# A change to a kernel

A Trainium2 kernel in raw Bass. Each change is traced through the code before it is run; then its result is given, and at the end why.

## The inputs

From the reference program:

~~~python
D_MODEL = 1024
BATCH = 1
SEQ = 512
DEPTH = 2
GRID_W = 64
CTX_LEN = 256
HEAD_DIM = 64
NA_HEADS = 4
NA_ROWS = 8
NA_COLS = 16
MLA_HEADS = 4
MLA_Q_LORA = 256
MLA_KV_LORA = 192
MLA_NOPE = 64
MLA_ROPE = 32
MLA_V = 64
SG_GROUPS = 4
SG_CHUNK = 128
SG_WIDTH = 256
GQA_HEADS = 4
GQA_KV_HEADS = 2
N_BRANCH = 4
BRANCH_WIDTH = 256
FFN_DIM = 2816
CONV_WIDTH = 3
Q_BLOCK = 128
ROPE_THETA = 10000.0
EPS = 1e-6
NEG_INF = -1e30
NA_IN = 3 * NA_HEADS * HEAD_DIM
MLA_IN = MLA_Q_LORA + MLA_KV_LORA + MLA_ROPE
SG_IN = 2 * SG_WIDTH
GQA_IN = (GQA_HEADS + 2 * GQA_KV_HEADS) * HEAD_DIM
IN_WIDTH = NA_IN + MLA_IN + SG_IN + GQA_IN
kernel_name = "hybrid_natten_mla_gmlp_gqa_diffusion_block"
~~~

The reference program's inputs, by name, type and shape:

~~~text
x: float32 [1, 512, 1024]
c: float32 [1, 1024]
ctx: float32 [1, 256, 1024]
c_ctx: float32 [1024]
w_ada: float32 [2, 1024, 6144]
b_ada: float32 [2, 6144]
w_in: float32 [2, 1024, 2272]
na_q_norm: float32 [2, 64]
na_k_norm: float32 [2, 64]
na_rpb: float32 [2, 4, 15, 31]
mla_cq_norm: float32 [2, 256]
mla_ckv_norm: float32 [2, 192]
mla_w_uq: float32 [2, 256, 384]
mla_w_ukv: float32 [2, 192, 512]
mla_q_norm: float32 [2, 96]
mla_k_norm: float32 [2, 96]
sg_v_norm: float32 [2, 256]
sg_w_s: float32 [2, 4, 128, 128]
sg_b_s: float32 [2, 4, 128]
gqa_q_norm: float32 [2, 64]
gqa_k_norm: float32 [2, 64]
w_branch: float32 [2, 4, 256, 1024]
w_gate: float32 [2, 4, 1024, 1024]
b_gate: float32 [2, 4, 1024]
w_out: float32 [2, 1024, 1024]
w_up: float32 [2, 1024, 5632]
conv_w: float32 [2, 3, 5632]
conv_b: float32 [2, 5632]
w_down: float32 [2, 2816, 1024]
~~~

## The kernel

This version passes the check below. Parts that the changes do not touch are left out, as marked.

~~~python
from contextlib import ExitStack
import concourse.bass as bass
from concourse import mybir
F32 = mybir.dt.float32
F32R = mybir.dt.float32r
ALU = mybir.AluOpType
ACT = mybir.ActivationFunctionType
AX = mybir.AxisListType
P = 128
D = 1024
KT = D // P
SEQ, CTX = 512, 256
T = SEQ + CTX
DEPTH = 2
GRID_W = 64
HD = 64
NHEAD = 4
FFN_T = 22
GROUPS = (8, 8, 6)
NBR = 4
BW = KT * P
MLA_K = 96
EPS = 1e-6
NAW = 896
NA_WIN = ((0, 256, 0), (0, 384, 256), (128, 384, 256), (256, 256, 640))
B_MLA, B_NA, B_GS = 6, 6, 9
B_IN = B_MLA + B_NA + B_GS
B_MERGE = KT * (NBR + 1)
B_LAYER = B_IN + B_MERGE + KT + 2 * FFN_T + KT * len(GROUPS)
N_BLOCKS = DEPTH * B_LAYER
ADA_T = 6 * KT
ADA_1 = 2 * KT
C_NAQ, C_NAK, C_GQ, C_GK, C_MQ, C_MK, C_CQ, C_CKV, C_MK2, C_BG = 0, 1, 2, 3, 4, 5, 6, 8, 10, 11
C_W0, C_W1, C_W2, C_CB = (C_BG + NBR * KT + 2 * FFN_T * i for i in range(4))
N_PAR = C_CB + 2 * FFN_T
M_ONE, M_256, M_192, M_64, M_MLA, M_ID = range(6)
SH1, SC1, G1, SH2, SC2, G2 = (KT * i for i in range(6))
PH_ADA, PH_NORM1, PH_MLA, PH_NA, PH_GS, PH_SG, PH_MERGE, PH_OUT, PH_NORM2, PH_FFN = 0, 1, 2, 4, 6, 8, 9, 10, 11, 12
PHASES = PH_FFN + 2 * len(GROUPS)
ROT_MLA = [(i // 16) * 16 + (i + 8) % 16 for i in range(32)]
ROT_GQA = [(i + 16) % 32 for i in range(32)]
SIGNALS = """
# ... lines 43 to 52 left out
    def __init__(self):
        self.v = {}
    def __getitem__(self, name):
        return self.v.get(name, 0)
    def advance(self, **counts):
        for name, n in counts.items():
            self.v[name] = self.v.get(name, 0) + n
def width(l):
    return T if l < DEPTH - 1 else SEQ
def mod_tiles(l):
    return (ADA_T, 2) if l < DEPTH - 1 else (ADA_T - ADA_1, 1)
def segs(w):
    return [(0, SEQ), (SEQ, CTX)] if w == T else [(0, SEQ)]
# ... lines 66 to 76 left out
                out.append((h, SEQ + j * P, [(SEQ, CTX)], None))
    return out
class Item:
    def __init__(self, to, src, rows, w, gain, idx=0, rope=None, z=None):
        self.to, self.src, self.rows, self.w, self.gain, self.idx, self.rope = to, src, rows, w, gain, idx, rope
        self.z = len(src) if z is None else z
def items(kind, l):
    w = width(l)
    if kind == "mla":
        return ([Item("cq", [(0, 0, P, M_256), (1, 0, P, M_256)], (0, P), w, C_CQ),
                 Item("ckv", [(2, 0, P, M_192), (3, 0, HD, M_192)], (0, P), T, C_CKV),
                 Item("kr", [(3, 64, 96, M_MLA)], (64, 96), T, C_MK, rope=2)]
                + [Item("mq", [(4 + h, 0, P, M_MLA)], (0, P), w, C_MQ, h, rope=2) for h in range(NHEAD)]
                + [Item("mk", [(8 + h, 0, P, M_64)], (0, P), T, C_MK2, 2 * h, z=2) for h in range(NHEAD // 2)])
    if kind == "na":
        return ([Item("nq", [(t, 0, P, M_64)], (0, P), w, C_NAQ, t, z=len(segs(w))) for t in range(2)]
                + [Item("nk", [(2 + t, 0, P, M_64)], (0, P), T, C_NAK, t, z=2) for t in range(2)])
    return ([Item("gq", [(t, 0, P, M_64)], (0, P), w, C_GQ, t, rope=0) for t in range(2)]
            + [Item("gk", [(2, 0, P, M_64)], (0, P), T, C_GK, 0, rope=0)])
def tile_widths(kind, l):
    w = width(l)
    return {"mla": [w, w, T, T] + [w] * 4 + [T] * 2, "na": [w, w, T, T], "gs": [w, w, T]}[kind]
def events(kind):
    g, s = (lambda t: ("gemm", t)), (lambda i: ("stat", i))
    if kind == "mla":
        return [g(0), g(1), g(2), s(0), g(3), g(4), s(1), s(2), g(5), s(3), g(6), s(4), g(7), s(5), g(8), s(6),
                g(9), s(7), s(8)]
    if kind == "na":
        return [g(0), g(1), s(0), g(2), s(1), g(3), s(2), s(3)]
    return [g(0), g(1), s(0), g(2), s(1), s(2)]
def block_of(kind, t):
    if kind == "mla" and t >= 4:
        return (4, t == 7) if t < 8 else (5, False)
    return t, True
def in_counts(kind, l):
    its = items(kind, l)
    n_rope = sum(i.rope is not None for i in its)
    return dict(sq=sum(len(i.src) for i in its), ss=len(its), y0=len(its), y_sq=len(its), newton=2 * len(its),
                in_zn=sum(i.z for i in its), in_hi=4 * (kind == "mla"), in_lo=4 * (kind == "mla"),
                rope_shuf=n_rope, rope_step=3 * n_rope, kr_copy=3 * (kind == "mla"),
                sub_gemm=5 * (kind == "mla"), h_perm=2 * KT * (kind == "na"), tok_copy=2 if kind == "gs" else 1, sg_u=2 * (kind == "gs"))
def att_counts(kind, l):
    ts = tasks(kind, l)
    n = len(ts)
    return dict(scores=n, s_max=n, s_nm=n, s_exp=n, s_rinv=n, s_norm=n, s_tr=n, s_pt=n, s_pv=n, s_hi=n, s_lo=n,
                s_tab=sum(t[3] is not None for t in ts))
def norm_counts(own_squares):
    return dict(sq=KT, ss=KT if own_squares else 1, y0=1, y_sq=1, newton=2, norm_u=KT, norm_v=KT, norm_hi=KT, norm_lo=KT)
MERGE_COUNTS = dict(sub_gemm=3 * KT, br_copy=NBR * KT, gate_sig=NBR * KT, gate_mul=NBR * KT,
                    gate_add=(NBR - 1) * KT, y_hi=KT, y_lo=KT)
def up_counts(w, n):
    return dict(up_lin=2 * n, up_tap=(2 * len(segs(w)) - 1) * 2 * n, up_conv=2 * n, up_act=n, up_mul=n, up_hi=n,
                up_lo=n)
def hybrid_backbone_kernel(nc, x_in, cc_in, cb_in, w_ada, w_mod, w_all, par, sg_gain, sg_ws, sg_bs, bias_na, mask_na,
                           adab_in, mats_in, rope_in, out):
    x_spill = nc.dram_tensor("x_spill", (P, KT * T), F32, kind="Internal").ap()
    es = ExitStack()
    with es:
        def sb(name, shape, dt=F32):
            return es.enter_context(nc.sbuf_tensor(name, shape, dt))
        def sem(name):
            return es.enter_context(nc.semaphore(name))
        XY = sb("XY", [P, KT * T])
# ... lines 140 to 143 left out
        RA = sb("RA", [P, 7680])
        TM = sb("TM", [P, 5, T])
        PAR, MOD = sb("PAR", [P, N_PAR]), sb("MOD", [P, 2, ADA_T + ADA_1])
        CC, ADAB = sb("CC", [P, KT, 2]), sb("ADAB", [P, DEPTH * ADA_T])
        SGG, SGW, SGB = sb("SGG", [P, 256]), sb("SGW", [P, NHEAD, P]), sb("SGB", [P, 2, P])
        MT = sb("MT", [P, 6, P])
        ROPE = sb("ROPE", [P, 4, SEQ])
        SM = sb("SM", [P, 64])
        PS = es.enter_context(nc.psum_tensor("PS", [P, 4096], F32))
        X3 = XY[:, :].rearrange("p (k t) -> p k t", k=KT)
        TAB = XY[:, 0:NHEAD * NAW].rearrange("p (h n) -> p h n", h=NHEAD)
        MASK = XY[:, NHEAD * NAW:(NHEAD + 1) * NAW]
        PB = [XY[:, 3584 + T * i:3584 + T * (i + 1)] for i in range(2)]
        PT = [XY[:, 5120:5120 + T], TM[:, 0, :]]
        SQ = [TM[:, 0, :], TM[:, 1, :]]
        Y0 = [TM[:, 2, :], XY[:, 4480:4480 + T]]
        RT = [TM[:, 3, :], XY[:, 4480 + T:4480 + 2 * T]]
        TT = TM[:, 4, :]
        def ra(at, a, b):
            return RA[:, at:at + a * b].rearrange("p (a b) -> p a b", a=a)
        MQ, MK, MV = ra(0, 4, T), ra(3072, 4, T), ra(6144, 6, 256)
        NQ, NK, NV = ra(0, 2, T), ra(1536, 2, T), ra(3072, 6, 256)
        GQ, GK, GV = ra(0, 2, T), ra(1536, 1, T), ra(2304, 6, P)
        SV, SU = ra(3072, 6, 256), ra(4608, 2, T)
        BR, SIG = ra(0, NBR, T), ra(3072, 2, T)
        UA, UG = ra(0, 2, T), ra(1536, 2, T)
        SHIFT_W = [RA[:, BW * i:BW * (i + 1)] for i in range(2)]
        SCALE_W, SCALE_P = [RA[:, 2560:2560 + BW], RA[:, 4608:4608 + BW]], RA[:, 2560 + BW:2560 + 2 * BW]
        TMF = TM[:, :, :].rearrange("p a t -> p (a t)")
        MOD_W = [RA[:, 4608:4608 + BW], TMF[:, 0:BW]]
        CB = [RA[:, 6656:6656 + BW], RA[:, 5632:5632 + BW]]
        MOD_P, MOD_ACC = TMF[:, BW:2 * BW], TMF[:, 2 * BW:2 * BW + 24]
        BANKS = PS[:, 0:6 * 512].rearrange("p (b n) -> p b n", b=6)
        def pair(i, w=T):
            return PS[:, 1024 * i:1024 * i + w]
        def bank(i):
            return PS[:, 512 * i:512 * i + 512]
        def colmajor(ap):
            return ap.rearrange("p (c r) -> p r c", c=GRID_W)
        def rowmajor(ap):
            return ap.rearrange("p (r c) -> p r c", c=GRID_W)
        EPSB = SM[:, 63:64]
        def hcm(f, k):
            if k < 6:
                return f[:, 4:8, :].rearrange("p a t -> p (a t)")[:, SEQ * k:SEQ * (k + 1)]
            return f[:, 0:2, :].rearrange("p a t -> p (a t)")[:, SEQ * (k - 6):SEQ * (k - 5)]
        def f_store(f, ft, o0, q0, kind):
            if kind == "na" and q0 < SEQ:
                return f[o0:o0 + HD, ft, 0:SEQ].rearrange("p (r c) -> p c r", c=GRID_W)[:, q0 // 8:q0 // 8 + 16, :]
            return f[o0:o0 + HD, ft, q0:q0 + P]
        def ps_out(j, o0, q0, kind):
            o = bank(6 + j % 2)[o0:o0 + HD, 0:P]
            return o.rearrange("p (c r) -> p c r", r=8) if kind == "na" and q0 < SEQ else o
        def operands(kind, h):
            if kind == "mla":
                return MQ[0:MLA_K, h, :], MK[0:MLA_K, h, :], MV, HD * h, HD * (h % 2), 2 + h // 2
            r = HD * (h % 2)
            if kind == "na":
                return NQ[r:r + HD, h // 2, :], NK[r:r + HD, h // 2, :], NV, HD * h, r, h // 2
            g = HD * (h // 2)
            return GQ[g:g + HD, h % 2, :], GK[g:g + HD, 0, :], GV, g, r, 6 + h // 2
        def dest(it):
            r0, r1 = it.rows
            if it.to in ("cq", "ckv"):
                return TT
            if it.to == "kr":
                return MK[r0:r1, 0, :]
            return {"mq": MQ, "nq": NQ, "nk": NK, "gq": GQ, "gk": GK}[it.to][r0:r1, it.idx, :]
        def rope_operands(it):
            r0, r1 = (64, 96) if it.to in ("mq", "kr") else it.rows
            d = MQ[r0:r1, it.idx, :] if it.to == "mq" else dest(it)
            return d[:, 0:SEQ], TT[r0:r1, 0:SEQ]
        S = {n: sem(n) for n in SIGNALS}
# ... lines 217 to 222 left out
        def wait(eng, name, value):
            if not isinstance(value, int) or value > 0:
                eng.wait_ge(S[name], value)
        def first(i):
            return isinstance(i, int) and i == 0
        def begin(eng, n, *others):
            for o in others:
                wait(eng, "phase_" + o, n)
        def end(eng, me):
            eng.drain().then_inc(S["phase_" + me], 1)
        def repeat(eng, n, body, peel_last=False):
            body(0, peel_last and n == 1)
            if n - peel_last > 1:
                with eng.Fori(1, n - peel_last) as i:
                    body(i, False)
            if peel_last and n > 1:
                body(n - 1, True)
        @block.sync
        def _(sp):
            def load(b, slot, first=False):
                if not first:
                    sp.wait_ge(S["w_hi"], b - 1)
                    sp.wait_ge(S["w_lo"], b - 1)
                sp.dma_start(W_st[:, slot, :], w_all[bass.ds(b, 1), :, :].rearrange("a p n -> (a p) n")
                             ).then_inc(w_loaded[slot], 16)
# ... lines 248 to 283 left out
            def load_mod(q, j):
                pool.dma_start(MOD_W[q], w_mod[bass.ds(j, 1), :, :].rearrange("a p n -> (a p) n")
                               ).then_inc(mod_loaded[q], 16)
            def modulation(l):
                n, streams = mod_tiles(l)
                for q in range(2):
                    load_mod(q, ADA_1 + ADA_T * l + q)
                with pool.Fori(1, n // 2) as i:
                    for q in range(2):
                        pool.wait_ge(S["mod_acc"], i * (2 * streams) + (2 * ADA_T * l + streams * (q - 1)))
                        load_mod(q, i * 2 + (ADA_1 + ADA_T * l + q))
# ... lines 295 to 326 left out
        def _(pe):
            base = Base()
            done = [0]
            def mm(o, lhsT, rhs, start, stop):
                return nc.tensor.matmul(o, lhsT, rhs, start=start, stop=stop)
            def have_block(b):
                pe.wait_ge(S["w_hi"], b + 1)
                pe.wait_ge(S["w_lo"], b + 1)
            def gemm(pi, w, slot, terms):
                n = len(terms)
                for k, (c, r, m, hi, lo) in enumerate(terms):
                    for q, (x, y) in enumerate(((W_hi, hi), (W_hi, lo), (W_lo, hi))):
                        for s0, sn in segs(w):
                            ins = mm(pair(pi)[0:m, s0:s0 + sn], x[0:r, slot, c:c + m], y[0:r, s0:s0 + sn],
                                     k == 0 and q == 0, k == n - 1 and q == 2)
                return ins
            def gemm_k(pi, w, slot, k, n, hi, lo):
                for q, (x, y) in enumerate(((W_hi, hi), (W_hi, lo), (W_lo, hi))):
                    for s0, sn in segs(w):
                        ins = mm(pair(pi)[:, s0:s0 + sn], x[:, slot, P * k:P * k + P], y[:, k, s0:s0 + sn],
                                 k == 0 and q == 0, k == n - 1 and q == 2)
                return ins
            def two_early_tiles(widths, b):
                n_hi, n_lo = base["norm_hi"] - KT, base["norm_lo"] - KT
                for k in range(KT):
                    for t in range(2):
                        if k == 0:
                            have_block(b + t)
                        if t == 0:
                            pe.wait_ge(S["norm_hi"], n_hi + k + 1)
                            pe.wait_ge(S["norm_lo"], n_lo + k + 1)
                        ins = gemm_k(t, widths[t], (b + t) % 2, k, KT, H_hi, H_lo)
                        if k == KT - 1:
                            ins.then_inc(S["block_done"], 1)
            def f_terms(cols, first, rows=(P, P), m=P):
                return [(c, rows[k % 2], m, F_hi[:, first + k, :], F_lo[:, first + k, :]) for k, c in enumerate(cols)]
            H_TERMS = [(P * k, P, P, H_hi[:, k, :], H_lo[:, k, :]) for k in range(KT)]
            def ada_tile(o, w):
                for k in range(KT):
                    ins = mm(o, w[:, P * k:P * k + P], CC[:, k, :], k == 0, k == KT - 1)
                return ins
            def ada():
                pe.wait_ge(S["silu_c"], 1)
                for j in range(KT):
                    pe.wait_ge(shift_loaded[j % 2], 16 * (j // 2 + 1))
                    ada_tile(PS[:, 2 * j:2 * j + 2], SHIFT_W[j % 2]).then_inc(S["ada_used"], 1)
            def norm(ph, w, own_squares=False):
                if not own_squares:
                    begin(pe, ph, "act", "dve")
# ... lines 376 to 388 left out
                base.advance(**norm_counts(True))
            def statistic(its, i):
                it = its[i]
                c = sum(len(x.src) for x in its[:i])
                pe.wait_ge(S["sq"], base["sq"] + c + len(it.src))
                wait(pe, "newton", base["newton"] + 2 * i - 1 if i else 0)
                o0, o1 = it.rows
                for s0, sn in segs(it.w):
                    for q, (_, r0, r1, mat) in enumerate(it.src):
                        ins = mm(pair(3)[o0:o1, s0:s0 + sn], MT[r0:r1, mat, o0:o1],
                                 SQ[(c + q) % 2][r0:r1, s0:s0 + sn], q == 0, q == len(it.src) - 1)
                ins.then_inc(S["ss"], 1)
            def in_phase(kind, l, ph):
# ... lines 402 to 408 left out
                for what, t in events(kind)[early:]:
                    if what == "stat":
                        statistic(its, t)
                        continue
                    if t >= 3:
                        i = max(n for n, x in enumerate(its) if any(s[0] == t - 3 for s in x.src))
                        pe.wait_ge(S["in_zn"], base["in_zn"] + sum(x.z for x in its[:i + 1]))
                    bk, is_last = block_of(kind, t)
                    slot = (b0 + bk) % 2
                    have_block(b0 + bk)
                    if kind == "mla" and t >= 8:
                        pe.wait_ge(S["in_lo"], base["in_lo"] + 4)
                        terms = f_terms([P * (t - 8), 256 + P * (t - 8)], 6, (P, HD))
                    elif kind == "mla" and t >= 4:
                        pe.wait_ge(S["in_lo"], base["in_lo"] + 2)
                        terms = f_terms([256 * (t - 4), 256 * (t - 4) + P], 4)
                    else:
                        terms = H_TERMS
                    gemm(t % 3, widths[t], slot, terms).then_inc(S["block_done" if is_last else "sub_gemm"], 1)
                if kind == "na":
                    pe.wait_ge(S["h_perm"], base["h_perm"] + 2 * KT)
                pe.wait_ge(S["in_zn"], base["in_zn"] + sum(x.z for x in its))
                if kind == "mla":
                    first, n_blocks, kg, nv, x_hi, x_lo = 5, 1, 2, 256, F_hi, F_lo
                elif kind == "na":
                    first, n_blocks, kg, nv, x_hi, x_lo = 4, 2, 4, 256, H_hi, H_lo
                else:
                    first, n_blocks, kg, nv, x_hi, x_lo = 3, 4, 2, 384, H_hi, H_lo
                for g in range(n_blocks):
                    b = b0 + first + g
                    have_block(b)
                    for tb in range(T // P):
                        for kk in range(kg):
                            k = g * kg + kk
                            r, c, kf = P, nv * kk, k
                            if kind == "mla":
                                r, c, kf = (P, HD)[k], 512 + 256 * k, 6 + k
                            if kind == "na" and tb < SEQ // P:
                                th, tl = (hcm(f, k)[:, P * tb:P * tb + P] for f in (F_hi, F_lo))
                            else:
                                th, tl = (x[0:r, kf, P * tb:P * tb + P] for x in (x_hi, x_lo))
                            wh, wl = (x[0:r, b % 2, c:c + nv] for x in (W_hi, W_lo))
                            last = k == kg * n_blocks - 1
                            mm(bank(tb)[:, 0:nv], th, wh, k == 0, False)
                            mm(bank(tb)[:, 0:nv], tl, wh, False, False)
                            ins = mm(bank(tb)[:, 0:nv], th, wl, False, last)
# ... lines 455 to 464 left out
            def attention(kind, l, ph):
                begin(pe, ph, "act", "dve")
                wait(pe, "rope_step", base["rope_step"])
                ts = tasks(kind, l)
                def scores(j):
                    h, q0, keys, _ = ts[j]
                    wait(pe, "s_exp", base["s_exp"] + j - 1 if j >= 2 else 0)
                    q, k, *_ = operands(kind, h)
                    c = 0
# ... lines 474 to 482 left out
                def transposes(j):
                    pe.wait_ge(S["s_norm"], base["s_norm"] + j + 1)
                    wait(pe, "s_pt", base["s_pt"] + j)
                    for t in range(sum(n for _, n in ts[j][2]) // P):
                        ins = nc.tensor.transpose(pair(2)[:, P * t:P * t + P], PB[j % 2][:, P * t:P * t + P],
                                                  MT[:, M_ID, :])
                    ins.then_inc(S["s_tr"], 1)
                def values(j):
                    h, q0, keys, _ = ts[j]
                    pe.wait_ge(S["s_pt"], base["s_pt"] + j + 1)
                    wait(pe, "s_lo", base["s_lo"] + j - 1 if j >= 2 else 0)
                    _, _, v, c, o0, _ = operands(kind, h)
                    kts = [(k0 + a) // P for k0, n in keys for a in range(0, n, P)]
                    for t, kt in enumerate(kts):
                        ins = mm(bank(6 + j % 2)[o0:o0 + HD, 0:P], v[:, kt, c:c + HD], PT[j % 2][:, P * t:P * t + P],
                                 t == 0, t == len(kts) - 1)
                    ins.then_inc(S["s_pv"], 1)
# ... lines 500 to 510 left out
            def gating(l, ph):
                begin(pe, ph, "act", "dve")
                n_ch = width(l) // P
                pe.wait_ge(S["sg_vn"], base["sg_vn"] + n_ch)
                for g in range(2):
                    for n in range(n_ch):
                        for e in range(2):
                            gg = 2 * g + e
                            ins = mm(pair(g)[HD * e:HD * e + HD, P * n:P * n + P], SV[:, n, HD * gg:HD * gg + HD],
                                     SGW[:, gg, :], True, True)
                    ins.then_inc(S["sg_mix"], 1)
                base.advance(sg_vn=n_ch, sg_mix=2)
            def merge(l, ph):
                begin(pe, ph, "act", "dve")
                w, b0 = width(l), done[0]
                def body(i, _):
                    for u in range(2):
                        b = b0 + (NBR + 1) * u
                        have_block(i * 10 + b)
                        for r in range(NBR):
                            wait(pe, "br_copy", i * 8 + (base["br_copy"] + NBR * u + r - 1))
                            gemm(2 + r % 2, w, b % 2, f_terms([256 * r, 256 * r + P], 2 * r)).then_inc(
                                S["sub_gemm" if r < NBR - 1 else "block_done"], 1)
                        for r in range(NBR):
# ... lines 535 to 550 left out
                def body(i, _):
                    for u in range(2):
                        if first(i) and u == 0:
                            continue
                        have_block(i * 2 + (b0 + u))
                        wait(pe, free, i * 2 + (base[free] + u - 1))
                        gemm(u, w, (b0 + u) % 2, f_terms([P * k for k in range(k_tiles)], 0)).then_inc(
                            S["block_done"], 1)
# ... lines 559 to 561 left out
            def ffn(l, ph):
                w = width(l)
                for g, n in enumerate(GROUPS):
# ... lines 565 to 568 left out
                    def body(i, _):
                        for u in range(4):
                            if first(i) and g == 0 and u < 2:
                                continue
                            have_block(i * 4 + (b0 + u))
                            wait(pe, "up_conv", i * 4 + (base["up_conv"] + u - 3))
                            gemm(u, w, (b0 + u) % 2, H_TERMS).then_inc(S["block_done"], 1)
                    repeat(pe, n // 2, body)
# ... lines 577 to 605 left out
        def _(act):
            base = Base()
            done = [0]
            def op(o, i, func, **kw):
                return nc.scalar.activation(o, i, func, **kw)
            def split_hi(b, slot, n_loads):
                act.wait_ge(w_loaded[slot], n_loads)
                op(W_hi[:, slot, :], W_st[:, slot, :], ACT.Copy).then_inc(S["w_hi"], 1)
            def used(i, per, b, stop=False):
                act.wait_ge(S["block_done"], i * per + (b + 1))
                if not stop:
                    split_hi(None, b % 2, i * (8 * per) + 16 * ((b + 2) // 2 + 1))
            def norm(ph, w, sc, sh, own_squares=False):
                if own_squares:
                    act.wait_ge(S["x_loaded"], 16 * (KT // 2))
# ... lines 621 to 645 left out
            def in_phase(kind, l, ph):
                begin(act, ph, "pe", "dve")
                wait(act, "x_spilled", 16 * l)
                its, b0 = items(kind, l), done[0]
                n_hi = 0
                for what, t in events(kind):
                    if what == "gemm":
                        bk, is_last = block_of(kind, t)
                        if is_last:
                            used(0, 0, b0 + bk)
                        else:
                            act.wait_ge(S["sub_gemm"], base["sub_gemm"] + (t - 4 if t < 8 else t - 5) + 1)
                        for i, it in enumerate(its):
                            if it.src[-1][0] != t:
                                continue
                            c = sum(len(x.src) for x in its[:i])
                            for q, (tile, r0, r1, _) in enumerate(it.src):
                                n, before = c + q - 2, 0
                                for m, x in enumerate(its):
                                    n -= len(x.src)
                                    if n < 0:
# ... lines 667 to 676 left out
                    y, r = Y0[t % 2][r0:r1, 0:it.w], RT[t % 2][r0:r1, 0:it.w]
                    wait(act, "newton", base["newton"] + 2 * (t - 1) if t >= 2 else 0)
                    op(y, pair(3)[r0:r1, 0:it.w], ACT.Abs_reciprocal_sqrt, bias=EPSB[r0:r1, :]
                       ).then_inc(S["y0"], 1)
                    act.wait_ge(S["y0"], base["y0"] + t + 1)
                    if t >= 2:
                        act.wait_ge(S["in_zn"], base["in_zn"] + sum(x.z for x in its[:t - 1]))
                    op(r, y, ACT.Square).then_inc(S["y_sq"], 1)
                    if it.to in ("cq", "ckv"):
                        for q, (_, s0, s1, _) in enumerate(it.src):
                            n_hi += 1
                            act.wait_ge(S["in_zn"], base["in_zn"] + n_hi)
                            op(F_hi[s0:s1, 3 + n_hi, 0:it.w], TT[s0:s1, 0:it.w], ACT.Copy).then_inc(S["in_hi"], 1)
                if kind == "mla":
                    act.wait_ge(S["rope_step"], base["rope_step"] + 3)
                    for h in range(1, NHEAD):
                        op(MK[64:96, h, :], MK[64:96, 0, :], ACT.Copy).then_inc(S["kr_copy"], 1)
                first, n_blocks = {"mla": (5, 1), "na": (4, 2), "gs": (3, 4)}[kind]
                for g in range(n_blocks):
                    used(0, 0, b0 + first + g)
                done[0] = b0 + first + n_blocks
# ... lines 698 to 704 left out
                else:
                    op((MV if kind == "mla" else NV)[:, :, :], BANKS[:, :, 0:256], ACT.Copy).then_inc(S["tok_copy"], 1)
                base.advance(**in_counts(kind, l))
            def attention(kind, l, ph):
# ... lines 709 to 711 left out
                def exp(j):
                    n = sum(x[1] for x in ts[j][2])
                    act.wait_ge(S["s_nm"], base["s_nm"] + j + 1)
                    if j >= 2:
                        act.wait_ge(S["s_tr"], base["s_tr"] + j - 1)
                    op(PB[j % 2][:, 0:n], pair(j % 2, n), ACT.Exp, scale=scale, bias=SM[:, 36 + j % 4:37 + j % 4],
                       accum_out=SM[:, 40 + j % 4:41 + j % 4]).then_inc(S["s_exp"], 1)
                def store_hi(j):
                    act.wait_ge(S["s_pv"], base["s_pv"] + j + 1)
                    _, _, _, _, o0, ft = operands(kind, ts[j][0])
                    q0 = ts[j][1]
                    op(f_store(F_hi, ft, o0, q0, kind), ps_out(j, o0, q0, kind), ACT.Copy).then_inc(S["s_hi"], 1)
                def copy_pt(j):
                    n = sum(x[1] for x in ts[j][2])
                    act.wait_ge(S["s_tr"], base["s_tr"] + j + 1)
                    wait(act, "s_pv", base["s_pv"] + j - 1 if j >= 2 else 0)
                    op(PT[j % 2][:, 0:n], pair(2, n), ACT.Copy).then_inc(S["s_pt"], 1)
                exp(0)
# ... lines 730 to 751 left out
            def merge(l, ph):
                begin(act, ph, "pe", "dve")
                w, b0 = width(l), done[0]
                def silu_c(c):
                    act.wait_ge(cb_loaded[c], 16 * (2 + l * (c == 0)))
                    op(CB[c], CB[c], ACT.Silu).then_inc(S["cb_silu"], 1)
                silu_c(0)
                def split_y(k):
                    act.wait_ge(S["gate_add"], base["gate_add"] + 3 * (k + 1))
                    op(F_hi[:, k, 0:w], X3[:, k, 0:w], ACT.Copy).then_inc(S["y_hi"], 1)
                def body(i, last):
                    for u in range(2):
                        b = b0 + (NBR + 1) * u
                        for r in range(NBR):
                            if r < NBR - 1:
                                act.wait_ge(S["sub_gemm"], i * 6 + (base["sub_gemm"] + 3 * u + r + 1))
                            else:
                                used(i, 10, b)
                            wait(act, "gate_mul", i * 8 + (base["gate_mul"] + NBR * (u - 1) + r + 1)
                                 if not first(i) or u else 0)
                            op(BR[:, r, 0:w], pair(2 + r % 2, w), ACT.Copy).then_inc(S["br_copy"], 1)
                        if first(i) and u == 0 and l < DEPTH - 1:
                            silu_c(1)
                        for r in range(NBR):
                            b += 1
                            used(i, 10, b)
                            wait(act, "gate_mul", i * 8 + (base["gate_mul"] + NBR * u + r - 1)
                                 if not first(i) or u or r > 1 else 0)
                            op(SIG[:, r % 2, 0:w], pair(r % 2, w), ACT.Sigmoid,
# ... lines 781 to 790 left out
                def body(i, final):
                    for u in range(2):
                        used(i, 2, b0 + u, stop=final)
                        if squares:
                            act.wait_ge(S[name], i * 2 + (base[name] + u + 1))
                            wait(act, "sq_sum", 0 if first(i) else i * 2 + (base["sq_sum"] + u - 1))
                            op(SQ[u][:, 0:w], XY[:, bass.ds(i * (2 * T) + u * T, w)], ACT.Square).then_inc(S["sq"], 1)
# ... lines 798 to 856 left out
        def _(dve):
            base = Base()
            done = [0]
            def tt(o, a, b, f):
                return nc.vector.tensor_tensor(o, a, b, f)
            def stt(o, a, s, b, f0, f1):
                return nc.vector.scalar_tensor_tensor(o, a, s, b, f0, f1)
            def sub(o, a, hi):
                return tt(o, a, hi.bitcast(F32), ALU.subtract)
            def split_lo(slot, n_hi):
                dve.wait_ge(S["w_hi"], n_hi)
                sub(W_lo[:, slot, :], W_st[:, slot, :], W_hi[:, slot, :]).then_inc(S["w_lo"], 1)
            def used(i, per, b, stop=False):
                dve.wait_ge(S["block_done"], i * per + (b + 1))
                if not stop:
                    split_lo(b % 2, i * per + (b + 3))
            def newton(r0, r1, w, n, ss):
                m, y, t = pair(3)[r0:r1, 0:w], Y0[n % 2][r0:r1, 0:w], RT[n % 2][r0:r1, 0:w]
                b = base["newton"] + 2 * n
                dve.wait_ge(S["y_sq"], base["y_sq"] + n + 1)
                dve.wait_ge(S["ss"], ss)
                stt(t, m, EPS, t, ALU.add, ALU.mult).then_inc(S["newton"], 1)
                dve.wait_ge(S["newton"], b + 1)
                stt(t, t, -3.0, y, ALU.add, ALU.mult).then_inc(S["newton"], 1)
                dve.wait_ge(S["newton"], b + 2)
            n_mod = [0]
            def one_plus_scale(c):
                m = MOD[:, :, c:c + KT]
                nc.vector.tensor_scalar(m, m, 1.0, -0.5, ALU.add, ALU.mult).then_inc(S["mod_step"], 1)
                n_mod[0] += 1
                dve.wait_ge(S["mod_step"], n_mod[0])
            def halve_gains(l):
                dve.wait_ge(S["par_loaded"], 16 * (l + 1))
                g = PAR[:, 0:C_BG]
                nc.vector.tensor_scalar_mul(g, g, -0.5).then_inc(S["mod_step"], 1)
                n_mod[0] += 1
                dve.wait_ge(S["mod_step"], n_mod[0])
            def ada():
                for j in range(KT):
                    dve.wait_ge(scale_loaded[j % 2], 16 * (j // 2 + 1))
                    for c in range(2):
                        if j == 0:
                            dve.wait_ge(S["cb_silu"], c + 1)
                        wait(dve, "scale_acc", 2 * j + c)
                        nc.vector.tensor_tensor_reduce(SCALE_P, SCALE_W[j % 2], CB[c], 1.0, 0.0, ALU.mult, ALU.add,
                                                       MOD[:, c, SC1 + j:SC1 + j + 1]).then_inc(S["scale_acc"], 1)
# ... lines 903 to 912 left out
                dve.wait_ge(S["mod_step"], n_mod[0])
            def norm(ph, w, own_squares=False):
                begin(dve, ph, "pe", "act")
                newton(0, P, w, 0, base["ss"] + (KT if own_squares else 1))
                def lo(k):
                    dve.wait_ge(S["norm_hi"], base["norm_hi"] + k + 1)
                    sub(H_lo[:, k, 0:w], (Y0[0], TT)[k % 2][:, 0:w], H_hi[:, k, 0:w]).then_inc(S["norm_lo"], 1)
                for k in range(KT):
                    wait(dve, "norm_v", base["norm_v"] + k - 1 if k >= 2 else 0)
                    tt(SQ[k % 2][:, 0:w], X3[:, k, 0:w], RT[0][:, 0:w], ALU.mult).then_inc(S["norm_u"], 1)
                    if k:
# ... lines 924 to 926 left out
            def in_phase(kind, l, ph):
                begin(dve, ph, "pe", "act")
                its, b0 = items(kind, l), done[0]
                z = n_lo = n_rope = 0
                for what, t in events(kind):
                    if what == "gemm":
                        bk, is_last = block_of(kind, t)
                        if is_last:
                            used(0, 0, b0 + bk)
                        else:
                            dve.wait_ge(S["sub_gemm"], base["sub_gemm"] + (t - 4 if t < 8 else t - 5) + 1)
                        if kind == "na":
                            for k in (2 * t, 2 * t + 1):
                                for f, x in ((F_hi, H_hi), (F_lo, H_lo)):
                                    nc.vector.tensor_copy(colmajor(hcm(f, k)), rowmajor(x[:, k, 0:SEQ].bitcast(F32))
                                                          ).then_inc(S["h_perm"], 1)
                        continue
                    it = its[t]
                    r0, r1 = it.rows
                    rt = RT[t % 2]
                    newton(r0, r1, it.w, t, base["ss"] + t + 1)
                    for q, (tile, s0, s1, _) in enumerate(it.src):
                        src, d = pair(tile % 3), dest(it) if it.to != "mk" else None
                        gain = PAR[s0:s1, it.gain + q:it.gain + q + 1]
                        if it.to in ("cq", "ckv"):
                            wait(dve, "in_lo", base["in_lo"] + n_lo)
                            stt(TT[s0:s1, 0:it.w], src[s0:s1, 0:it.w], gain, rt[s0:s1, 0:it.w], ALU.mult, ALU.mult
                                ).then_inc(S["in_zn"], 1)
                            z += 1
                            n_lo += 1
                            dve.wait_ge(S["in_hi"], base["in_hi"] + n_lo)
                            sub(F_lo[s0:s1, 3 + n_lo, 0:it.w], TT[s0:s1, 0:it.w], F_hi[s0:s1, 3 + n_lo, 0:it.w]
                                ).then_inc(S["in_lo"], 1)
                        elif kind == "na":
                            stt(colmajor(d[:, 0:SEQ]), rowmajor(src[r0:r1, 0:SEQ]), gain, rowmajor(rt[r0:r1, 0:SEQ]),
                                ALU.mult, ALU.mult).then_inc(S["in_zn"], 1)
                            if it.w == T:
                                stt(d[:, SEQ:T], src[r0:r1, SEQ:T], gain, rt[r0:r1, SEQ:T], ALU.mult, ALU.mult
                                    ).then_inc(S["in_zn"], 1)
                            z += it.z
                        elif it.to == "mk":
                            for h in range(2):
                                e0, e1 = HD * h, HD * (h + 1)
                                stt(MK[0:HD, it.idx + h, :], src[e0:e1, 0:T], PAR[e0:e1, it.gain:it.gain + 1],
                                    rt[e0:e1, 0:T], ALU.mult, ALU.mult).then_inc(S["in_zn"], 1)
                            z += it.z
                        else:
                            stt(d[:, 0:it.w], src[r0:r1, 0:it.w], gain, rt[r0:r1, 0:it.w], ALU.mult, ALU.mult
                                ).then_inc(S["in_zn"], 1)
                            z += 1
                    if it.rope is not None:
                        dve.wait_ge(S["in_zn"], base["in_zn"] + z)
                        dl, s = rope_operands(it)
                        wait(dve, "in_lo", base["in_lo"] + n_lo)
                        wait(dve, "rope_step", base["rope_step"] + 3 * n_rope)
                        nc.vector.stream_shuffle(s, dl, ROT_MLA if it.rope else ROT_GQA).then_inc(S["rope_shuf"], 1)
                        n_rope += 1
                if kind == "mla":
                    dve.wait_ge(S["bias_loaded"], 16 * (l + 1))
                    dve.wait_ge(S["mask_loaded"], 16 * (l + 1))
                    for h in range(NHEAD):
                        tt(TAB[:, h, :], TAB[:, h, :], MASK, ALU.add).then_inc(S["mask_step"], 1)
                    dve.wait_ge(S["mask_step"], NHEAD * (l + 1))
                first, n_blocks = {"mla": (5, 1), "na": (4, 2), "gs": (3, 6)}[kind]
                for g in range(n_blocks):
# ... lines 992 to 1012 left out
                def store_lo(j):
                    dve.wait_ge(S["s_hi"], base["s_hi"] + j + 1)
                    _, _, _, _, o0, ft = operands(kind, ts[j][0])
                    q0 = ts[j][1]
                    sub(f_store(F_lo, ft, o0, q0, kind), ps_out(j, o0, q0, kind), f_store(F_hi, ft, o0, q0, kind)
                        ).then_inc(S["s_lo"], 1)
                def normalise(j):
                    n = sum(x[1] for x in ts[j][2])
                    dve.wait_ge(S["s_exp"], base["s_exp"] + j + 1)
                    r = SM[:, 44 + j % 4:45 + j % 4]
                    nc.vector.reciprocal(r, SM[:, 40 + j % 4:41 + j % 4]).then_inc(S["s_rinv"], 1)
                    dve.wait_ge(S["s_rinv"], base["s_rinv"] + j + 1)
                    nc.vector.tensor_scalar_mul(PB[j % 2][:, 0:n], PB[j % 2][:, 0:n], r).then_inc(S["s_norm"], 1)
# ... lines 1026 to 1043 left out
                def step(ins):
                    ins.then_inc(S["sg_step"], 1)
                    c[0] += 1
                    dve.wait_ge(S["sg_step"], c[0])
# ... lines 1048 to 1071 left out
                def mod_tile(i, s):
                    dve.wait_ge(mod_loaded[s % 2], i * (8 * per) + (8 * ADA_T * l + 16 * (s // 2 + 1)))
                    for c in range(streams):
                        if first(i) and s == 0:
                            dve.wait_ge(S["cb_silu"], 2 * l + c + 3)
                        wait(dve, "mod_acc", i * (per * streams) + (2 * ADA_T * l + streams * s + c))
                        if s == 0:
                            wait(dve, "mod_fold", i * streams + KT * l)
                        k = per * c + s
                        nc.vector.tensor_tensor_reduce(MOD_P, MOD_W[s % 2], CB[c], 1.0, 0.0, ALU.mult, ALU.add,
                                                       MOD_ACC[:, k:k + 1]).then_inc(S["mod_acc"], 1)
                def fold(i):
                    dve.wait_ge(S["mod_acc"], i * (per * streams) + (2 * ADA_T * l + streams * per))
                    for c in range(streams):
                        tt(MOD[:, c, bass.ds(i * per + ADA_1, per)], MOD_ACC[:, per * c:per * (c + 1)],
                           ADAB[:, bass.ds(i * per + (ADA_T * l + ADA_1), per)], ALU.add).then_inc(S["mod_fold"], 1)
                def split_y(k):
                    dve.wait_ge(S["y_hi"], base["y_hi"] + k + 1)
                    sub(F_lo[:, k, 0:w], X3[:, k, 0:w], F_hi[:, k, 0:w]).then_inc(S["y_lo"], 1)
# ... lines 1091 to 1216 left out
def kernel(**inputs):
# ... lines 1218 to 1222 left out
    def feat(v):
        return v.reshape(-1, P, v.shape[-1]).transpose(1, 0, 2)
    def pad_rows(v, n):
        return np.concatenate([v, np.zeros((n - v.shape[0],) + v.shape[1:], f)], 0)
    def col_tile(w):
        return feat(w).reshape(P, -1)
    def fill(w):
        return np.concatenate([w, np.zeros((P, BW - w.shape[1]), f)], 1)
# ... lines 1231 to 1234 left out
    cb_in = np.stack([np.tile(a["c"], (P, 1)), np.tile(a["c_ctx"], (P, 1))])
    adab_in = np.concatenate([a["b_ada"][l].reshape(-1, P).T for l in range(DEPTH)], 1)
    blocks, pars, sgg, sgw, sgb, bias = [], [], [], [], [], []
    o_mla, o_sg, o_gqa = 768, 768 + 480, 768 + 480 + 512
    qc, qr = np.arange(P) // 8, np.arange(P) % 8
    kc, kr = np.arange(384) // 8, np.arange(384) % 8
    dr = kr[None, :] - qr[:, None] + 7
    def window(query0, key0, n):
        q, k = query0 + qc[:, None], key0 + kc[None, :n]
        start = np.clip(q - 8, 0, GRID_W - 16)
        ok = (k >= start) & (k < start + 16)
        return np.clip(k - q + 15, 0, 30), np.where(ok, 0.0, -1e30).astype(f)
    wins = [window(0, 0, 256), window(16, 0, 384), window(48, 32, 256)]
    mask_na = np.concatenate([m for _, m in wins], 1)
    for l in range(DEPTH):
        wi = a["w_in"][l]
        cols = lambda c, n=P: wi[:, c:c + n]
        gq = wi[:, o_gqa:o_gqa + 256].reshape(D, 2, 2, HD)
        ckv1 = np.concatenate([cols(o_mla + 384, 64), cols(o_mla + 448, 32), np.zeros((D, 32), f)], 1)
        b = [col_tile(cols(o_mla)), col_tile(cols(o_mla + P)), col_tile(cols(o_mla + 256)), col_tile(ckv1)]
        uq = a["mla_w_uq"][l].reshape(256, NHEAD, MLA_K)
        uq = np.concatenate([uq, np.zeros((256, NHEAD, P - MLA_K), f)], 2)
        b.append(np.concatenate([col_tile(uq[:, h]) for h in range(NHEAD)], 1))
        ukv = pad_rows(a["mla_w_ukv"][l], 256).reshape(256, NHEAD, 2, HD)
        b.append(np.concatenate([feat(ukv[:, :, e].reshape(256, 256)).reshape(P, 512) for e in range(2)], 1))
        b += [col_tile(cols(P * t)) for t in range(4)]
        b += list(feat(wi[:, 512:768]).reshape(P, 2, BW).transpose(1, 0, 2))
        b += [col_tile(gq[:, :, r].reshape(D, P)) for r in range(2)] + [col_tile(cols(o_gqa + 256))]
        vs = np.concatenate([wi[:, o_gqa + 384:o_gqa + 512], wi[:, o_sg + 256:o_sg + 512]], 1)
# ... lines 1264 to 1281 left out
        for c, name in ((C_NAQ, "na_q_norm"), (C_NAK, "na_k_norm"), (C_GQ, "gqa_q_norm"), (C_GK, "gqa_k_norm")):
            pr[:, c] = np.tile(a[name][l], 2)
        pr[:MLA_K, C_MQ], pr[:MLA_K, C_MK] = a["mla_q_norm"][l], a["mla_k_norm"][l]
        pr[:, C_MK2] = np.tile(a["mla_k_norm"][l][:HD], 2)
# ... lines 1286 to 1292 left out
        sgg.append(np.tile(a["sg_v_norm"][l], (P, 1)))
# ... lines 1294 to 1304 left out
    rope = np.zeros((P, 4, SEQ), f)
# ... lines 1306 to 1319 left out
    for name in arrays:
        arrays[name] = np.ascontiguousarray(arrays[name], dtype=f)
        args[name] = nc.dram_tensor(name, arrays[name].shape, F32, kind="ExternalInput").ap()
    out = nc.dram_tensor("out", (P, KT, SEQ), F32, kind="ExternalOutput").ap()
# ... lines 1324 to 1327 left out
~~~

## The check

Each version is built for the chip and then run in the instruction-level simulator with its race detector on. The run must end, and the outputs must be finite and agree with the reference within bounds. A version can fail by a data race, a semaphore race, a deadlock, NaN or inf, wrong values, a read of memory that it has not written, or a refusal by the build. The simulator fills memory that was never written with NaN and refuses most reads of bytes that still belong to an earlier tile.

## Change 1, to the kernel above

~~~diff
--- before.py
+++ after.py
@@ -83,11 +83,11 @@
 def items(kind, l):
     w = width(l)
     if kind == "mla":
-        return ([Item("cq", [(0, 0, P, M_256), (1, 0, P, M_256)], (0, P), w, C_CQ),
-                 Item("ckv", [(2, 0, P, M_192), (3, 0, HD, M_192)], (0, P), T, C_CKV),
-                 Item("kr", [(3, 64, 96, M_MLA)], (64, 96), T, C_MK, rope=2)]
-                + [Item("mq", [(4 + h, 0, P, M_MLA)], (0, P), w, C_MQ, h, rope=2) for h in range(NHEAD)]
-                + [Item("mk", [(8 + h, 0, P, M_64)], (0, P), T, C_MK2, 2 * h, z=2) for h in range(NHEAD // 2)])
+        return ([Item("ckv", [(0, 0, P, M_192), (1, 0, HD, M_192)], (0, P), T, C_CKV),
+                 Item("kr", [(1, 64, 96, M_MLA)], (64, 96), T, C_MK, rope=2),
+                 Item("cq", [(2, 0, P, M_256), (3, 0, P, M_256)], (0, P), w, C_CQ)]
+                + [Item("mk", [(4 + h, 0, P, M_64)], (0, P), T, C_MK2, 2 * h, z=2) for h in range(NHEAD // 2)]
+                + [Item("mq", [(6 + h, 0, P, M_MLA)], (0, P), w, C_MQ, h, rope=2) for h in range(NHEAD)])
     if kind == "na":
         return ([Item("nq", [(t, 0, P, M_64)], (0, P), w, C_NAQ, t, z=len(segs(w))) for t in range(2)]
                 + [Item("nk", [(2 + t, 0, P, M_64)], (0, P), T, C_NAK, t, z=2) for t in range(2)])
@@ -95,18 +95,18 @@
             + [Item("gk", [(2, 0, P, M_64)], (0, P), T, C_GK, 0, rope=0)])
 def tile_widths(kind, l):
     w = width(l)
-    return {"mla": [w, w, T, T] + [w] * 4 + [T] * 2, "na": [w, w, T, T], "gs": [w, w, T]}[kind]
+    return {"mla": [T, T, w, w] + [T] * 2 + [w] * 4, "na": [w, w, T, T], "gs": [w, w, T]}[kind]
 def events(kind):
     g, s = (lambda t: ("gemm", t)), (lambda i: ("stat", i))
     if kind == "mla":
-        return [g(0), g(1), g(2), s(0), g(3), g(4), s(1), s(2), g(5), s(3), g(6), s(4), g(7), s(5), g(8), s(6),
+        return [g(0), g(1), s(0), g(2), s(1), g(3), g(4), s(2), s(3), g(5), g(6), s(4), g(7), s(5), g(8), s(6),
                 g(9), s(7), s(8)]
     if kind == "na":
         return [g(0), g(1), s(0), g(2), s(1), g(3), s(2), s(3)]
     return [g(0), g(1), s(0), g(2), s(1), s(2)]
 def block_of(kind, t):
     if kind == "mla" and t >= 4:
-        return (4, t == 7) if t < 8 else (5, False)
+        return (5, False) if t < 6 else (4, t == 9)
     return t, True
 def in_counts(kind, l):
     its = items(kind, l)
@@ -416,18 +416,22 @@
                     bk, is_last = block_of(kind, t)
                     slot = (b0 + bk) % 2
                     have_block(b0 + bk)
-                    if kind == "mla" and t >= 8:
+                    if kind == "mla" and t >= 6:
                         pe.wait_ge(S["in_lo"], base["in_lo"] + 4)
-                        terms = f_terms([P * (t - 8), 256 + P * (t - 8)], 6, (P, HD))
+                        terms = f_terms([256 * (t - 6), 256 * (t - 6) + P], 6)
                     elif kind == "mla" and t >= 4:
                         pe.wait_ge(S["in_lo"], base["in_lo"] + 2)
-                        terms = f_terms([256 * (t - 4), 256 * (t - 4) + P], 4)
+                        terms = f_terms([P * (t - 4), 256 + P * (t - 4)], 4, (P, HD))
                     else:
                         terms = H_TERMS
                     gemm(t % 3, widths[t], slot, terms).then_inc(S["block_done" if is_last else "sub_gemm"], 1)
                 if kind == "na":
                     pe.wait_ge(S["h_perm"], base["h_perm"] + 2 * KT)
-                pe.wait_ge(S["in_zn"], base["in_zn"] + sum(x.z for x in its))
+                p_last, order = {}, []
+                for t in range(len(widths)):
+                    p_last[t % 3] = t
+                for p in sorted(p_last, key=lambda p: p_last[p]):
+                    order += [2 * p, 2 * p + 1]
                 if kind == "mla":
                     first, n_blocks, kg, nv, x_hi, x_lo = 5, 1, 2, 256, F_hi, F_lo
                 elif kind == "na":
@@ -437,12 +441,15 @@
                 for g in range(n_blocks):
                     b = b0 + first + g
                     have_block(b)
-                    for tb in range(T // P):
+                    for tb in order:
+                        if g == 0 and tb % 2 == 0:
+                            i = max(n for n, x in enumerate(its) if any(s[0] == p_last[tb // 2] for s in x.src))
+                            pe.wait_ge(S["in_zn"], base["in_zn"] + sum(x.z for x in its[:i + 1]))
                         for kk in range(kg):
                             k = g * kg + kk
                             r, c, kf = P, nv * kk, k
                             if kind == "mla":
-                                r, c, kf = (P, HD)[k], 512 + 256 * k, 6 + k
+                                r, c, kf = (P, HD)[k], 512 + 256 * k, 4 + k
                             if kind == "na" and tb < SEQ // P:
                                 th, tl = (hcm(f, k)[:, P * tb:P * tb + P] for f in (F_hi, F_lo))
                             else:
@@ -654,7 +661,7 @@
                         if is_last:
                             used(0, 0, b0 + bk)
                         else:
-                            act.wait_ge(S["sub_gemm"], base["sub_gemm"] + (t - 4 if t < 8 else t - 5) + 1)
+                            act.wait_ge(S["sub_gemm"], base["sub_gemm"] + t - 3)
                         for i, it in enumerate(its):
                             if it.src[-1][0] != t:
                                 continue
@@ -934,7 +941,7 @@
                         if is_last:
                             used(0, 0, b0 + bk)
                         else:
-                            dve.wait_ge(S["sub_gemm"], base["sub_gemm"] + (t - 4 if t < 8 else t - 5) + 1)
+                            dve.wait_ge(S["sub_gemm"], base["sub_gemm"] + t - 3)
                         if kind == "na":
                             for k in (2 * t, 2 * t + 1):
                                 for f, x in ((F_hi, H_hi), (F_lo, H_lo)):
@@ -950,6 +957,7 @@
                         gain = PAR[s0:s1, it.gain + q:it.gain + q + 1]
                         if it.to in ("cq", "ckv"):
                             wait(dve, "in_lo", base["in_lo"] + n_lo)
+                            wait(dve, "rope_step", base["rope_step"] + 3 * n_rope)
                             stt(TT[s0:s1, 0:it.w], src[s0:s1, 0:it.w], gain, rt[s0:s1, 0:it.w], ALU.mult, ALU.mult
                                 ).then_inc(S["in_zn"], 1)
                             z += 1
~~~

### Trace

1. Hunks in order.
- `items`: the mla list becomes ckv, kr, cq, mk0, mk1, mq0..3. ckv reads tiles 0 and 1, kr tile 1, cq tiles 2 and 3, mk tiles 4 and 5, mq tiles 6 to 9.
- `tile_widths`, `events`, `block_of`: widths and statistic order follow; tiles 4 and 5 use block 5, tiles 6 to 9 use block 4.
- PE gemm terms: F tiles 4,5 feed mk, F tiles 6,7 feed mq; the `in_lo` thresholds stay 2 and 4.
- PE token projection: one `in_zn` wait is split into one per PSUM pair, with a new `order` of banks; mla F index becomes `4 + k`.
- ACT and DVE: the `sub_gemm` threshold becomes `t - 3`.
- DVE: a `rope_step` wait is added before a cq/ckv write of `TT`.
- No hunk touches the host packing in `kernel`, nor the ACT lines that fill F_hi from `TT`.

2. PSUM pair reuse in the gemms. The lines are `i = max(n ...)` and `pe.wait_ge(S["in_zn"], base["in_zn"] + sum(x.z ...))`. The z values are 2,1,2,2,2,1,1,1,1. Tile 3 reuses tile 0's pair and waits for 2; tile 4 reuses tile 1 (ckv and kr) and waits for 3; tiles 5 and 6 (after cq's tiles 2 and 3) wait for 5; tile 7 waits for 7; tile 8 for 9; tile 9 for 10. Each wait covers the last item reading the old tile, and the item's squares precede its statistic. Pair reuse closes.

3. Can the event order deadlock? PE g(4) needs `in_zn` 3 and `in_lo` 2, both from DVE's s(0) and s(1), which precede it in all queues. g(6) needs `in_lo` 4, from s(2), issued before g(5). g(7) needs 7, from s(3); g(8) needs 9, from s(4); g(9) needs 10, from s(5). Every statistic is issued before the gemm that needs it. No cycle shows in the printed waits; the SQ reuse wait in ACT is partly left out.

4. Block accounting. `block_of` gives non-last blocks for t = 4..8, so `sub_gemm` gets 5, equal to `in_counts`, and `t - 3` gives 1..5. t = 9 increments `block_done` for block 4, as `used(0, 0, b0 + 4)` expects. Block 5 was split after block 3 finished, so `have_block(b0 + 5)` at t = 4 is met; block 4 stays in its slot until t = 9. Counts agree.

5. Token projection. For mla, `p_last` is {0: 9, 1: 7, 2: 8}, so `order` is 2,3,4,5,0,1 with waits 11, 12, 13. For na, `p_last` is {0: 3, 1: 1, 2: 2}; for gs {0: 0, 1: 1, 2: 2}. Each bank pair is written only after its last item is read. ckv lies in F tiles 4 and 5, matching `4 + k`. This holds.

6. `TT` between kr's rotation and cq. The shuffle writes `TT[64:96, 0:SEQ]`, and three `rope_step` increments follow; rotate is left out. The new wait with `n_rope` = 1 demands base + 3 before cq's write, so the shuffled values are consumed first. The shuffle itself waits `in_lo` 2, so ckv's reads are over. This side closes.

7. `TT` between DVE's cq write and ACT's copy into F_hi. ACT runs `n_hi += 1`, then `act.wait_ge(S["in_zn"], base["in_zn"] + n_hi)`, then `op(F_hi[s0:s1, 3 + n_hi, ...], TT[...], ACT.Copy)`. Does `n_hi` still equal the count of the matching write?
- In the old order cq gave `in_zn` 1,2 and ckv gave 3,4, so it did.
- Now ckv part 0 is 1, ckv part 1 is 2, kr is 3, cq part 0 is 4, cq part 1 is 5.
- ACT at ckv waits 1 and 2: right.
- ACT at cq part 0 has `n_hi` = 3 and waits for base + 3, which kr's write meets. cq part 0's write makes it 4.
- ACT at cq part 1 waits for 4, which part 0's write meets.

8. Does anything else order them? Before this copy at t = 2, ACT waits `newton` base + 2, `y0` base + 3, and `in_zn` base + 2 from `its[:1]`. None follows a DVE write later than kr's. After its Square increments `y_sq` to 3, ACT goes straight to the copy. DVE only then passes `dve.wait_ge(S["y_sq"], ...)`, does two newton steps over w columns, and issues the `stt` into `TT[0:128, 0:w]`.
In the other direction, DVE's cq part 0 waits `in_lo` 2 and `rope_step` 3; neither follows ACT's third copy. So ACT's read and DVE's write of the same `TT` bytes are unordered both ways. The Trainium skill, on the architecture page, states that engines are independent and only semaphores order them.

9. The same gap continues: DVE's `sub` for part 0 waits `in_hi` base + 3, which the early copy meets, so F_hi would hold old ckv or rotated values. Part 1's copy waits 4, while part 1's `stt` waits `in_lo` 3 and `rope_step` 3: unordered too. The bytes were written earlier by ckv over all T columns and 128 partitions, so NaN is not the first symptom.

10. Host packing. `b = [col_tile(cols(o_mla)), col_tile(cols(o_mla + P)), col_tile(cols(o_mla + 256)), col_tile(ckv1)]` still puts the q columns in blocks 0 and 1, with kv and rope columns in 2 and 3. Tile 0 is read through block 0 but is now ckv. Thus ckv would be formed from q columns and kr from q columns 192 to 223, finite and wrong. The append after it is partly left out, yet the passing version relied on this order. Blocks 4 and 5 (uq, ukv) still match.

11. Weighing. Two faults stand: the `in_zn` threshold that lags by one for cq, and the weight blocks in the old order. Wrong values would appear only when outputs are compared. The unordered access to `TT` occurs in layer 0's mla phase, on every schedule, and the race detector should meet it during the run. The forecast is a data race between ACT's copy of `TT` and DVE's cq write.

Verdict before the run: it fails with a data race (chance of passing: 2 in 100).

### Result

The version failed with a data race.

~~~text
RaceCondition: Single-core race (core 0)
READ(TM) without proper synchronization with prior op WRITE(TM) which is Pool instruction #17, but this READ is only synchronized with Pool instructions through #4.
Prior Instruction I-134 :  PL TensorTensor wait:S[rope_shuf]>=1 out=[dt.float32@TM_set+248832:[[3840, 32], [1, 512]]] in=[dt.float32@TM_set+248832:[[3840, 32], [1, 512]], dt.float32@ROPE_set+132608:[[2048, 32], [1, 512]]] op=AluOpType.mult  update:S[rope_step]++1
[cut]
~~~

## Trying a fix

Step 7 found it: `n_hi` omits kr's `in_zn`. The unsynchronized `READ(TM)` is likely ACT's third copy, unordered with Pool #17, I-134's multiply on `TT[64:96]`; the reader is cut. The repair must count preceding items' z, and reorder the weight blocks of step 10.

~~~diff
--- before.py
+++ after.py
@@ -693,5 +693,5 @@
                         for q, (_, s0, s1, _) in enumerate(it.src):
                             n_hi += 1
-                            act.wait_ge(S["in_zn"], base["in_zn"] + n_hi)
+                            act.wait_ge(S["in_zn"], base["in_zn"] + sum(x.z for x in its[:t]) + q + 1)
                             op(F_hi[s0:s1, 3 + n_hi, 0:it.w], TT[s0:s1, 0:it.w], ACT.Copy).then_inc(S["in_hi"], 1)
                 if kind == "mla":
@@ -1260,5 +1260,5 @@
         gq = wi[:, o_gqa:o_gqa + 256].reshape(D, 2, 2, HD)
         ckv1 = np.concatenate([cols(o_mla + 384, 64), cols(o_mla + 448, 32), np.zeros((D, 32), f)], 1)
-        b = [col_tile(cols(o_mla)), col_tile(cols(o_mla + P)), col_tile(cols(o_mla + 256)), col_tile(ckv1)]
+        b = [col_tile(cols(o_mla + 256)), col_tile(ckv1), col_tile(cols(o_mla)), col_tile(cols(o_mla + P))]
         uq = a["mla_w_uq"][l].reshape(256, NHEAD, MLA_K)
         uq = np.concatenate([uq, np.zeros((256, NHEAD, P - MLA_K), f)], 2)
~~~

ACT now waits for 1, 2, 4 and 5. Count 4 follows DVE's `rope_step` wait, so Pool's write, DVE's write and ACT's copy are ordered. DVE reaches that write without needing ACT's third copy, so no cycle appears. The reordered blocks match tiles 0 to 3. The left-out Pool loop and SQ wait could still assume the old item order, but the printed counts fit, so a pass is likely. Chance of passing: 88 in 100.

The patched version passed the check.

The pass shows that the two hunks suffice together under the check; neither was run alone, so the block swap is not proven by a run of its own. The block swap changes no wait, so the new `in_zn` wait is what removed the race. This bears out ACT's copy as the reader that the message cuts. The patched version was not run on a chip. The patch cures the fault: ACT waits for the write whose bytes it copies, and no more. The new item order and the split waits stay. The forecast was a guess about the left-out Pool loop and SQ wait.

## Why change 1 failed

A copy out of a shared scratch buffer must be ordered after the write whose bytes it copies; here ACT's count was one too low for that. Count 3 comes from kr's write to `MK`, before kr's shuffle and Pool's rotation in `TT`, so ACT's third copy was also unordered with the Pool multiply that the message names. This comes from the code's semaphore counts and from the Trainium skill's architecture page, by which engines synchronize only through semaphores. Before the change no item stood between the cq and ckv parts, so `n_hi` matched `in_zn`, and kr's shuffle waited for `in_lo` 4, after all four copies. On a chip ACT could copy `TT` before cq exists.

The trace in hindsight. Steps 7 and 8 decided the case, and they hold: `n_hi` is 3 where cq part 0's write makes `in_zn` 4.

Step 11 is false in "a data race between ACT's copy of `TT` and DVE's cq write": the message pairs a read with Pool's write of kr's rotation. Step 6 tested the rotation only against DVE's cq write, not against ACT's copy. The DVE pair is also unordered in the code, but no run shows it.

Step 6 rested partly on rotate, which is left out; the message shows its Pool multiply on `TM`, incrementing `rope_step`. Step 10's second fault, the old weight-block order, was not reached by the failing run; the patched version removes it by reordering the first four blocks.

To carry over. When items that share a scratch buffer are reordered, recompute every semaphore threshold kept by a private counter, such as `n_hi` against `in_zn`. Then test each early read against every engine that writes the buffer, the Pool rotation included.
